# A change to a kernel

A Trainium2 kernel in raw Bass. Each change is traced through the code before it is run; then its result is given, and at the end why.

## The inputs

From the reference program:

~~~python
D_MODEL = 1024
BATCH = 1
SEQ = 256
DEPTH = 2
GRID_W = 64
NA_HEADS = 8
NA_HEAD_DIM = 64
NA_WIDTH = NA_HEADS * NA_HEAD_DIM
NA_WIN_R = 8
NA_WIN_C = 16
DA_HEADS = 4
DA_HEAD_DIM = 64
DA_V_DIM = 2 * DA_HEAD_DIM
DA_WIDTH = DA_HEADS * DA_V_DIM
MIX_WIDTH = NA_WIDTH + DA_WIDTH
IN_COLS = 4 * NA_WIDTH + 4 * DA_WIDTH
Q_BLOCK = 128
T5_BUCKETS = 32
T5_MAX_EXACT = 8
T5_MAX_DIST = 128
NORM_EPS = 1e-6
SUBLN_EPS = 1e-5
N_A_LAYERS = DEPTH // 2
N_B_LAYERS = DEPTH - N_A_LAYERS
POOL_WINDOWS = (2, 4, 8, 16)
N_POOL_GROUPS = len(POOL_WINDOWS)
POOL_GROUP = D_MODEL // N_POOL_GROUPS
HEAD_DIM = 128
N_HEADS = D_MODEL // HEAD_DIM
MOBA_BLOCK = 256
MOBA_TOPK = 3
Q_CHUNK = 64
D_FF = ((8 * D_MODEL // 3 + 255) // 256) * 256
ROPE_THETA = 10000.0
EPS = 1e-6
N_SUBLAYERS = 3
N_MOD = 3 * N_SUBLAYERS
MACARON_WEIGHT = 0.5
_drawn_inputs = setup_inputs
def setup_inputs(seed=0):
    out = dict(first_inputs(seed))
    for name, value in second_inputs(seed + 1).items():
        if name != "x":
            out[name + "_2"] = value
    return out
def setup_inputs(seed=0):
    import zlib
    import numpy as np
    out = dict(_drawn_inputs(seed))
    spreads = {}
    factors = {'norm_g': 5.13,
     'na_rpb': 4.675,
     'subln_g': 8.0,
     'final_g': 4.998,
     'kv_norm_2': 5.571,
     'k_norm_2': 8.0,
     'q_norm_2': 8.0}
    for name, (base, spread) in spreads.items():
        noise = np.random.default_rng([zlib.crc32(name.encode()), seed]).standard_normal(out[name].shape)
        drawn = base * np.exp(spread * noise) if base else spread * noise
        out[name] = __import__('jax').numpy.asarray(drawn.astype(out[name].dtype))
    for name, factor in factors.items():
        out[name] = (out[name] * factor).astype(out[name].dtype)
    return out
~~~

## The kernel

This version passes the check below. Parts that the changes do not touch are left out, as marked.

~~~python
import math
from contextlib import ExitStack
import numpy as np
import concourse.bass as bass
from concourse import mybir
ALU = mybir.AluOpType
ACT = mybir.ActivationFunctionType
AX = mybir.AxisListType
F32 = mybir.dt.float32
F32R = mybir.dt.float32r
P = 128
D = 1024
T = 256
NT = T // P
KC = D // P
DEPTH = 2
# ... lines 17 to 28 stand in the diff
NEG = -1e30
N_VEC = 20
FOLDS = ((0, 1), (2, 3, 4, 5), (6, 7), (8, 9, 10), (11, 12, 13), (14, 15, 16), (17, 18), (19,))
QUAD = 32
QUIET = (("pool", ("up", 0, 1)), ("kv", ("up", 1, 0)))
ADA_RING = 4
# ... lines 35 to 52 left out
IN_GROUPS = (("q", "b"), ("k", "b"), ("v", "b"), ("q", "a"), ("k", "a"), ("v", "a"), ("g", "b"), ("g", "a"))
class Signals:
    def __init__(self, ctx, nc, known):
        self.ctx, self.nc, self.known = ctx, nc, known
        self.sems, self.count, self.seen = {}, {}, {}
    def sem(self, kind):
        if kind not in self.sems:
            self.sems[kind] = self.ctx.enter_context(self.nc.semaphore(kind))
        return self.sems[kind]
    def inc(self, kind, *key):
        self.count[kind] = self.count.get(kind, 0) + 1
        assert (kind, key) not in self.seen, (kind, key)
        self.seen[kind, key] = self.count[kind]
        return self.sem(kind), 1
    def same(self, kind, key, other, other_key):
        self.seen[kind, key] = (other, self.seen[other, other_key])
    def at(self, kind, *key):
        assert not self.known or (kind, key) in self.known, (kind, key)
        value = self.known.get((kind, key), 1)
        if isinstance(value, tuple):
            kind, value = value
        return self.sem(kind), value
# ... lines 75 to 95 left out
        column_groups(("up", layer, i), ffn_in[layer, i],
                      [((g * GC, (g + 1) * GC), (DFF + g * GC, DFF + (g + 1) * GC)) for g in range(NG)])
        row_pairs(("down", layer, i), ffn_out[layer, i])
    for layer in range(DEPTH):
# ... lines 100 to 127 left out
def program(nc, known, x_in, w_in, w_out, ffn_in, ffn_out, pool_w, w_kv, w_q, w_o, ada_w, kv_ada_w,
# ... lines 129 to 134 left out
    HALF_SLOTS = KC // 2
# ... lines 136 to 138 left out
    for layer in range(DEPTH):
# ... lines 140 to 167 left out
        for layer in range(DEPTH):
# ... lines 169 to 174 left out
    with ExitStack() as ctx:
        S = Signals(ctx, nc, known.get("signals", {}))
        job_bank, acc_bank = Banks(known.get("jobs", {})), Banks(known.get("accs", {}))
        def sb(name, shape, dt=F32, where=None):
# ... lines 179 to 192 left out
        ident = sb("ident", [P, P])
# ... lines 194 to 200 left out
        stat = sb("stat", [P, 64])
# ... lines 202 to 209 left out
        ffn_act = hn[:, 1, :].rearrange("p (r t c) -> p r t c", r=2, t=NT)
        with ExitStack() as one:
            qT = {b: sb(f"q{b}T", [P, 4, T], where=one) for b in "ab"}
            kT = {b: sb(f"k{b}T", [P, 4, T], where=one) for b in "ab"}
            vv = {b: sb(f"v{b}", [P, NT, 512], where=one) for b in "ab"}
            gg = {b: sb(f"g{b}", [P, NT, 512], where=one) for b in "ab"}
            lg1 = sb("lg1", [P, 2, NT, T], where=one)
            pr1 = sb("pr1", [P, 4, NT, T], where=one)
            pT1 = sb("pT1", [P, 2, NT, T], where=one)
            bias1 = sb("bias1", [P, BIASES, NT, T], where=one)
# ... lines 220 to 243 left out
        raw_in = [ctx.enter_context(nc.semaphore(f"raw_in{i}")) for i in range(RAW)]
        ada_in = [ctx.enter_context(nc.semaphore(f"ada_in{i}")) for i in range(ADA_RING)]
        bias_in = [ctx.enter_context(nc.semaphore(f"bias_in{i}")) for i in range(BIASES)]
        x_in_sem = [ctx.enter_context(nc.semaphore(f"x_loaded{t}")) for t in range(NT)]
# ... lines 248 to 251 left out
        row_out = {name: ctx.enter_context(nc.semaphore(f"row_out{i}")) for i, name in enumerate(ROWS)}
        row_in = {name: ctx.enter_context(nc.semaphore(f"row_in{i}")) for i, name in enumerate((*ROWS, "final"))}
        stores = [name for steps in ROW_STORES.values() for name in steps.values()]
        half_in = ctx.enter_context(nc.semaphore("first_half_loaded"))
        first_in = ctx.enter_context(nc.semaphore("first_constants_loaded"))
        const_in = ctx.enter_context(nc.semaphore("constants_loaded"))
        late_in = ctx.enter_context(nc.semaphore("late_constants_loaded"))
        mask_in = ctx.enter_context(nc.semaphore("mask_loaded"))
        out_sem = ctx.enter_context(nc.semaphore("out_stored"))
        first_consts = [(ident[:], identity), (gcols[:], norm_cols)]
        consts = [(bcols[:], ada_b_cols),
# ... lines 263 to 268 stand in the diff
            return stat[:, i:i + n]
        NORMS = {"a0": (0, None), "a1": (1, None), "f00": (3, (0, 1)), "pool": (4, (3, 4)),
                 "f01": (5, (6, 7)), "kv": (9, (9, 10)), "f10": (6, (11, 12)), "moba": (7, (14, 15)),
                 "f11": (8, (17, 18))}
        pool_units = set()
        for layer in range(DEPTH):
# ... lines 275 to 306 left out
        def na_stat(h):
            return 4 + 4 * (h % 4)
# ... lines 309 to 315 left out
        def da_stat(h, m):
            return 20 + 4 * (2 * (h % 2) + m)
# ... lines 318 to 329 left out
        def _(sp):
            sp.dma_start(x[:, 0, :], x_in[0:P, :]).then_inc(x_in_sem[0], 16)
            for u in range(NU):
# ... lines 333 to 335 left out
                into = raw[:, u % RAW, :].rearrange("p (k n) -> p k n", k=parts[0].shape[1])
# ... lines 337 to 350 left out
                for j in ada_at(u - 1):
                    if j >= ADA_RING:
                        sp.wait_ge(*S.at("ada_used", j - ADA_RING))
                    part, pair = divmod(j, HALF_SLOTS)
                    w, col = vec_src[part // 2]
                    col += 512 * (part % 2)
                    rows = w[2 * pair * P:(2 * pair + 2) * P, col:col + 512].rearrange("(k p) n -> p k n", p=P)
# ... lines 358 to 371 left out
        def _(pool):
# ... lines 373 to 400 left out
            def rope_keys(g):
                pool.wait_ge(*S.at("kv_copied", g))
                pool.wait_ge(*S.at("trig_ready"))
                for t in range(NT):
                    src = qk[:, t, g * 512:(g + 1) * 512].rearrange("p (h d) -> p h d", d=DH)
# ... lines 406 to 492 left out
        def _(act):
# ... lines 494 to 518 left out
            def stage_second(name, t, scale, shift, part, kind="xT_done"):
# ... lines 520 to 522 left out
                for k in (2 * part, 2 * part + 1):
                    kk = 4 + k
                    block_ = bank(b)[:, k * P:(k + 1) * P]
                    ins = act.activation(block_, block_, ACT.Identity, scale=scale[:, kk:kk + 1],
                                         bias=shift[:, kk:kk + 1] if shift is not None else 0.0)
# ... lines 528 to 539 left out
            def norm(name, last, front=norm_front):
# ... lines 541 to 552 left out
                stat, scaled = front(name, 1)
# ... lines 554 to 557 left out
            def copy_pT(into, b, width, *key):
                act.wait_ge(*S.at("pT_done", *key))
                act.activation(into, bank(b)[:, 0:width], ACT.Copy).then_inc(*S.inc("pT_ready", *key))
            def row_store(name):
# ... lines 562 to 565 left out
                act.activation(mod_lines[:, i % 2, :], bank(job_bank["row", name])[0:KC, 0:P], ACT.Copy).then_inc(
                    *S.inc("row_copied", name))
                act.wait_ge(*S.at("row_copied", name))
                act.dma_start(row_of[name].rearrange("o (k p) -> (o k) p", p=P), mod_lines[:, i % 2, :]).then_inc(
                    row_out[name], 16)
# ... lines 571 to 587 stand in the diff
            act.activation(ccol[:, 1, 0:1], minus_half[:, 0:1], ACT.Exp).then_inc(*S.inc("tables_loaded"))
            def encoder_work(layer, s):
                for what, i in short_work(layer, s):
                    if what == "da_pT":
# ... lines 592 to 600 stand in the diff
                        if i:
                            act.wait_ge(*S.at("sub_squares", layer, i - 1))
                        act.activation(hn[:, :, 512 + i * P:512 + (i + 1) * P],
                                       bank(b)[:, 0:NT * P].rearrange("p (t c) -> p t c", t=NT), ACT.Copy)
# ... lines 605 to 608 left out
                    elif what == "yT":
                        for part in range(2):
                            stage_second(("y", layer), i, subc[:, layer, :], None, part, "yT_done")
                        high_part(("y", layer), i, 1, "yT_done")
                    elif what == "na_scores":
# ... lines 614 to 626 stand in the diff
                act.activation(w_hi[:, 0, 0:UNIT // 2], raw[:, 0, 0:UNIT // 2], ACT.Copy).then_inc(
                    *S.inc("first_hi_ready"))
                act.wait_ge(raw_in[0], 16)
                act.activation(w_hi[:, 0, UNIT // 2:UNIT], raw[:, 0, UNIT // 2:UNIT], ACT.Copy).then_inc(
# ... lines 631 to 642 left out
                for t in range(NT):
                    act.wait_ge(x_in_sem[t], 16)
                    act.activation(hn[:, t, :], x[:, t, :], ACT.Square, accum_out=st(t)).then_inc(
# ... lines 646 to 648 left out
            for layer in range(DEPTH):
# ... lines 650 to 654 left out
                if layer == 0:
# ... lines 656 to 658 left out
                    act.activation(lamt[:, :, 2:4], lamt[:, :, 0:2], ACT.Exp).then_inc(*S.inc("lambda_exp"))
                    load_bias(0)
                    load_bias(1)
                for s in range(32):
                    for g in range(8):
                        if s == group_end(g):
                            what, kind = IN_GROUPS[g]
# ... lines 666 to 669 left out
                            def evacuate(into, fn=ACT.Copy, at=0, scale=1.0):
                                if layer:
                                    return act.activation(into, ps[:, b:b + 2, :], fn, scale=scale)
                                for t in range(NT):
                                    ins = act.activation(into[:, t, :], bank(b + t), fn, scale=st(at + t))
                                return ins
                            if what in "qk":
                                if g:
# ... lines 678 to 684 stand in the diff
                    if column_fill(s):
                        fill(u0 + column_fill(s))
                if layer == DEPTH - 1:
                    act.dma_start(row[:], final_row.broadcast_to([P, D])).then_inc(row_in["final"], 16)
# ... lines 689 to 695 left out
            def final_front(name, t):
                def stat():
                    final_stat(name, t)
                def scaled():
                    act.wait_ge(*S.at("x_ready", "f00", t))
                    act.wait_ge(*S.at("rsqrt_ready", "f00", t))
                    act.activation(hn[:, t, :], hn[:, t, :], ACT.Copy, scale=st(2 + t)).then_inc(
# ... lines 703 to 706 left out
            def final_stat(name, t):
                act.wait_ge(*S.at("x_ready", "fin", t))
                if t:
                    act.wait_ge(*S.at("squares_ready", "f00", 0))
                act.activation(squares_of_x, x[:, t, :], ACT.Square, accum_out=st(t)).then_inc(
                    *S.inc("squares_ready", "fin", t))
                act.wait_ge(*S.at("xg_ready", t))
                act.activation(squares_of_xg, hn[:, t, :], ACT.Square, accum_out=st(2 + t)).then_inc(
                    *S.inc("squares_ready", name, t))
            def copy_kT(s):
                if s in K_T:
                    g = K_T[s]
                    for pair in range(2):
                        act.wait_ge(*S.at("kT_done", g, pair))
                        b = job_bank["kT", g, pair]
                        h0 = 4 * g + 2 * pair
                        act.activation(kvT[:, h0:h0 + 2, :].rearrange("p h c -> p (h c)"), bank(b), ACT.Copy).then_inc(
                            *S.inc("kT_ready", g, pair))
            def ffn(layer, i):
                name = ("up", layer, i)
                u0 = first[name]
                def high_act(g):
                    act.wait_ge(*S.at("actT_done", name, g))
                    b = job_bank["actT", name, g]
                    act.activation(a_hi[:, 2 * g:2 * g + 2, :].rearrange("p k c -> p (k c)"), bank(b),
                                   ACT.Copy).then_inc(*S.inc("a_hi_ready", name, g))
                for s in range(4 * NG):
                    for g in range(NG):
                        if s == group_end(g):
                            act.wait_ge(*S.at("acc_done", name, g, 1))
                            if g:
                                act.wait_ge(*S.at("act_ready", name, g - 1))
                            b = acc_bank[(*name, g)]
                            act.activation(ffn_tanh, ps[:, b:b + 2, 0:GC], ACT.Tanh, scale=0.5).then_inc(
# ... lines 741 to 746 stand in the diff
                        row_store(ROW_STORES[name][s])
                    if name == ("up", 0, 0) and s in (38, 42):
                        row_load(ROW_STORES[name][s - 6], pool_rows[:, (s - 38) // 4, :])
# ... lines 750 to 763 left out
            def pooled_high_half(t, half):
                b = job_bank["mix", t, half]
                act.wait_ge(*S.at("mix_done", t, half))
                act.activation(h_hi[:, 4 * half:4 * half + 4, t * P:(t + 1) * P],
                               bank(b).rearrange("p (k c) -> p k c", k=4), ACT.Copy).then_inc(
# ... lines 769 to 791 left out
            for s in range(16):
# ... lines 793 to 798 left out
                for g in [g for g in range(4) if group_end(g) == s]:
                    act.wait_ge(*S.at("acc_done", "kv", g, 1))
                    b = acc_bank["kv", g]
                    into = (qk if g < 2 else kvv)[:, :, (g % 2) * 512:(g % 2) * 512 + 512]
# ... lines 803 to 829 left out
            def mb_exps(t, c, heads=range(4)):
                rs = mb_stat(t, c)
# ... lines 832 to 885 left out
        def _(dve):
# ... lines 887 to 935 left out
            def ada(j):
                part, pair = divmod(j, HALF_SLOTS)
                dve.wait_ge(ada_in[j % ADA_RING], 16 * (j // ADA_RING + 1))
                acc = bank(ADA_BANK)
                for i in range(2):
                    k = 2 * pair + i
                    src, c = ada_raw[:, j % ADA_RING, i, :], ccol[:, 2, k:k + 1]
# ... lines 943 to 945 left out
                    into = ada_acc[:] if k == KC - 1 else acc
# ... lines 947 to 991 left out
            def stage_first(name, t, scale, shift, kind="xT_done"):
                b = job_bank[kind, name, t, 0]
                dve.wait_ge(*S.at(kind, name, t, 0))
                both = bank(b).rearrange("p (k c) -> p k c", k=4)
# ... lines 996 to 1045 left out
            def first_norm():
# ... lines 1047 to 1070 left out
                dve.tensor_scalar(st(0, NT), st(0, NT), 1.0 / D, EPS, ALU.mult, ALU.add).then_inc(
                    *S.inc("mean_ready", "a0"))
                lows(4)
                dve.wait_ge(*S.at("rsqrt_ready", "a0"))
                dve.tensor_scalar(st(2, NT), st(0, NT), 0.5, None, ALU.mult).then_inc(*S.inc("half_root_ready"))
# ... lines 1076 to 1088 stand in the diff
                for layer in range(DEPTH):
                    link(dve.tensor_tensor(lamr[:, layer, 0:4:2, :], lamr[:, layer, 0:4:2, :],
                                           lamr[:, layer, 1:4:2, :], ALU.mult))
                for layer in range(DEPTH):
                    ins = dve.tensor_reduce(lamt[:, layer, 0:2], lamr[:, layer, 0:4:2, :], AX.X, ALU.add)
# ... lines 1094 to 1109 left out
            def rotary_factors():
                for t in range(NT):
                    dve.wait_ge(*S.at("x_ready", "f01", t))
# ... lines 1113 to 1144 left out
            def encoder_work(layer, s):
                for what, h in short_work(layer, s):
                    if what == "ada_reduce":
                        reduce_vectors(h)
                    elif what == "qkT":
                        q_or_k, kind = IN_GROUPS[h]
                        into = (qT if q_or_k == "q" else kT)[kind]
# ... lines 1152 to 1160 stand in the diff
                            bias_wait(n)
                            if h:
# ... lines 1163 to 1169 stand in the diff
                        for m in range(2):
                            if h:
# ... lines 1172 to 1178 stand in the diff
                        dve.wait_ge(*S.at("exp_ready", "da", layer, h, 0))
                        dve.wait_ge(*S.at("exp_ready", "da", layer, h, 1))
                        link(dve.reciprocal(st(r1, 2), st(r1, 2)))
                        link(dve.scalar_tensor_tensor(out=st(r1, 2), in0=st(r1, 2), scalar=lamt[:, layer, 4:5],
                                                      in1=st(r0, 2), op0=ALU.mult, op1=ALU.mult))
# ... lines 1184 to 1187 left out
                        dve.reciprocal(st(52 + NT * h, NT), st(r0, NT)).then_inc(*S.inc("diff_ready", layer, h))
                    elif what == "na_out":
                        r = stat[:, na_stat(2 * h):na_stat(2 * h) + 8].rearrange("p (j c) -> p c j", c=4)[:, 0:NT, :]
                        dve.wait_ge(*S.at("exp_ready", "na", layer, 2 * h + 1))
                        link(dve.reciprocal(r, r))
                        dve.wait_ge(*S.at("out_done", "na", layer, h))
                        b = job_bank["out", "na", layer, h]
                        pair = hn[:, :, h * 2 * DH_NA:(h + 1) * 2 * DH_NA].rearrange("p t (j d) -> p t j d", j=2)
                        dve.tensor_tensor(pair, bank(b)[:, 0:NT * P].rearrange("p (t j d) -> p t j d", t=NT, j=2),
                                          r.unsqueeze(3).broadcast_to([P, NT, 2, DH_NA]), ALU.mult).then_inc(
                            *S.inc("y_ready", "na", layer, h))
                    elif what == "sub_mean":
                        dve.wait_ge(*S.at("sub_squares", layer, HEADS_DA - 1))
                        dve.tensor_scalar(st(44, NT * HEADS_DA), st(44, NT * HEADS_DA), 1.0 / DV_DA, SUB_EPS,
                                          ALU.mult, ALU.add).then_inc(*S.inc("mean_ready", "sub", layer))
# ... lines 1203 to 1257 left out
                dve.tensor_scalar(x[:, t, :], hn[:, t, :], st(t), None, ALU.mult).then_inc(*S.inc("x_ready", "f00", t))
            def ffn(layer, i):
# ... lines 1260 to 1268 left out
                def gate(g):
# ... lines 1270 to 1275 left out
                    dve.tensor_tensor(ffn_act[:, g % 2], ps[:, b:b + 2, GC:2 * GC], ffn_gate, ALU.mult).then_inc(
# ... lines 1277 to 1296 left out
                d = first["down", layer, i]
                fill(d + 2)
                low_act(NG - 1)
# ... lines 1300 to 1305 stand in the diff
            def gate01(t):
                dve.wait_ge(*S.at("acc_done", ("pool",), t))
                both = bank(acc_bank[("pool",), t], 2)
                dve.wait_ge(row_in["pool"], 16)
                dve.tensor_tensor(both, both, pool_gate, ALU.mult).then_inc(*S.inc("gated01", t))
            def add01(t):
                dve.wait_ge(*S.at("gated01", t))
                dve.tensor_tensor(x[:, t, :], bank(acc_bank[("pool",), t], 2), x[:, t, :], ALU.add).then_inc(
                    *S.inc("x_ready", "f01", t))
            def modulate_half(t, half):
# ... lines 1316 to 1322 left out
                dve.tensor_tensor(hn[:, t, c], hn[:, t, c], pool_rows[:, 1, c], ALU.add).then_inc(
# ... lines 1324 to 1361 left out
            def rope_views(t, c):
                src = bank(acc_bank["q", c] + t).rearrange("p (h d) -> p h d", d=DH)
# ... lines 1364 to 1422 left out
            def mb_logits(t, c, heads=range(4)):
                rs = mb_stat(t, c)
# ... lines 1425 to 1440 left out
            def mb_out(t, c):
                rs = mb_stat(t, c)
# ... lines 1443 to 1503 left out
        def _(pe):
            uses, last_job = [], {b: None for b in JOB_BANKS}
            def job(kind, key, freed):
                b = next(iter(last_job))
                before = last_job.pop(b)
                if before:
                    pe.wait_ge(*S.at(*before))
                last_job[b] = freed
                job_bank[(kind, *key)] = b
                return b
# ... lines 1514 to 1619 left out
            def transpose_half(name, t, half, event, waits=()):
                lhs_wait(waits)
                b = job(event, (name, t, half), ("h_lo_ready", name, t, half))
                src = {"f01": x_hat01, "a0": x}.get(name, hn)
# ... lines 1624 to 1632 left out
            def mix_part(half, to, of):
# ... lines 1634 to 1640 left out
                if of == to:
                    ins.then_inc(*S.inc("mix_done", to, half))
# ... lines 1643 to 1653 left out
            def encoder_work(layer, s):
                for what, h in short_work(layer, s):
                    if what == "ada":
                        fold_sums(h)
                    elif what == "qkT":
                        pe.wait_ge(*S.at("qk_staged", layer, h))
                        for pair in range(2):
                            b = job("qkT", (layer, h, pair), ("qkT_half" if pair == 0 else "qkT_ready", layer, h))
                            for c in range(2):
                                for t in range(NT):
                                    col = (2 * pair + c) * P
# ... lines 1665 to 1710 stand in the diff
                        pe.wait_ge(*S.at("v_ready", layer, "b"))
                        pe.wait_ge(*S.at("pT_ready", *key))
                        b = job("out", key, ("sub_squares", layer, h))
                        for t in range(NT):
                            for c in range(NT):
                                ins = pe.matmul(bank(b)[:, t * P:(t + 1) * P], pT1[:, h % 2, c, t * P:(t + 1) * P],
# ... lines 1717 to 1727 left out
            for layer in range(DEPTH):
# ... lines 1729 to 1739 left out
                def freed(g):
                    what, kind = IN_GROUPS[g]
# ... lines 1742 to 1759 left out
            def keys_T(s):
                if s in K_T:
# ... lines 1762 to 1764 left out
                    for pair in range(2):
                        b = job("kT", (g, pair), ("kT_ready", g, pair))
                        for c in range(2):
                            for t in range(NT):
                                col = g * 512 + (2 * pair + c) * P
                                ins = pe.transpose(bank(b)[:, c * T + t * P:c * T + (t + 1) * P],
                                                   rot[:, t, col:col + P], ident[:])
                        ins.then_inc(*S.inc("kT_done", g, pair))
            def ffn(layer, i, norm_name, gate_vec, after_name):
                name, down = ("up", layer, i), ("down", layer, i)
                def actT(g):
                    pe.wait_ge(*S.at("act_ready", name, g))
# ... lines 1777 to 1784 stand in the diff
                    b = job("row", (row_name,), ("row_copied", row_name))
                    pe.transpose(bank(b)[0:KC, 0:P], mods[:, ROWS[row_name], :], ident[:]).then_inc(
                        *S.inc("row_turned", row_name))
# ... lines 1788 to 1914 left out
            o_half(2, 1)
            del last_job[ADA_BANK]
            norm_T("f11", 0)
# ... lines 1918 to 1923 stand in the diff
    start = np.clip(c - WIN_C // 2, 0, GRID_W - WIN_C)
    dr = r[None, :] - r[:, None] + WIN_R - 1
    dc = c[None, :] - c[:, None] + WIN_C - 1
    inside = (c[None, :] >= start[:, None]) & (c[None, :] < start[:, None] + WIN_C)
    assert rows <= WIN_R
    return dr, np.clip(dc, 0, 2 * WIN_C - 2), inside
def t5_index():
    rel = np.arange(T)[None, :] - np.arange(T)[:, None]
    a = np.abs(rel)
    af = np.maximum(a, 1).astype(np.float32)
    large = 8 + (np.log(af / np.float32(8)) / np.float32(math.log(128 / 8)) * np.float32(8)).astype(np.int32)
    return np.where(rel > 0, 16, 0) + np.where(a < 8, a, np.minimum(large, 15))
# ... lines 1936 to 1944 left out
def kernel(**inputs):
    import concourse.bacc as bacc
    from concourse.bass_utils import run_bass_kernel_spmd
    def get(name):
        return np.ascontiguousarray(np.asarray(inputs[name]))
    def cols(a):
        return np.moveaxis(a.reshape(*a.shape[:-1], KC, P), -1, 0)
    def tiles(a):
# ... lines 1953 to 1964 stand in the diff
        "norm_cols": cols(np.concatenate([get("norm_g"), get("final_g")[None], get("norm_g_2").reshape(6, D),
# ... lines 1966 to 1973 stand in the diff
        "qk_rows": np.broadcast_to(np.stack([get("q_norm_2")[0], get("k_norm_2")]), (P, 2, DH)),
        "pool_cols": cols(get("pool_scale_2")[0]),
        "rope": tiles(np.stack([np.cos(angle), np.sin(angle)]).astype(f32).transpose(1, 0, 2).reshape(T, DH))
        .reshape(P, NT, 2, DH // 2),
        "causal": np.concatenate([np.where(np.arange(n)[None, :] <= np.arange(P)[:, None] + n - P, f32(0), f32(NEG))
# ... lines 1979 to 1993 left out
~~~

## The check

Each version is built for the chip and then run in the instruction-level simulator with its race detector on. The run must end, and the outputs must be finite and agree with the reference within bounds. A version can fail by a data race, a semaphore race, a deadlock, NaN or inf, wrong values, a read of memory that it has not written, or a refusal by the build. The simulator fills memory that was never written with NaN and refuses most reads of bytes that still belong to an earlier tile. The race detector takes semaphore waits and drains, with what follows from them, as order. Queue order serves between TensorE's matmuls and transposes, except in the row-tile case below; on another engine it does not order a compute instruction's write after an earlier compute instruction's read, whatever the distance. It also counts as data races, when nothing orders them, two engines on one PSUM bank and 32-partition quadrant, reads included; two matmuls from different row tiles of one tiling mode into one bank and quadrant; and two Pool instructions in which different Q7 cores both read or both write the same 16 partitions, the cores being counted from each operand's start partition. A wait on an engine's compute instruction covers its earlier compute instructions. Most reads of SBUF or PSUM bytes last written under another tensor's name are refused, padding included.

## Change 1, to the kernel above

~~~diff
--- before.py
+++ after.py
@@ -17,12 +17,15 @@
 HEADS_NA, DH_NA = 8, 64
 HEADS_DA, DV_DA = 4, 128
 GRID_W, WIN_R, WIN_C = 64, 8, 16
+GRID_R = T // GRID_W
+QB = 64
 DFF = 2816
 GC = 256
 NG = DFF // GC
 NH, DH = 8, 128
 UNIT = 2048
 LOW_PIECE = 512
+X_AWAY, X_BACK = 13, 25
 RAW, RING = 6, 4
 BIASES = 2
 EPS, SUB_EPS = 1e-6, 1e-5
@@ -263,6 +266,17 @@
                   (ccol[:, 0, :], c_cols), (subc[:], sub_cols), (poolc[:], pool_cols),
                   (lamr[:], lam_rows), (qk_norm[:], qk_rows), (trig[:], rope)]
         N_FIRST, N_CONST = 16 * len(first_consts), 16 * len(consts)
+        x_rows = nc.dram_tensor("x_rows", (T, D), F32, kind="Internal").ap()
+        x_away = ctx.enter_context(nc.semaphore("x_away"))
+        x_back = ctx.enter_context(nc.semaphore("x_back"))
+        def grid_row(r):
+            return x[r % 2 * GRID_W:(r % 2 + 1) * GRID_W, r // 2, :]
+        k_mix = kT["b"]
+        v_mix = qT["b"].rearrange("p k c -> p (k c)").rearrange("p (m c) -> p m c", m=2)
+        K_NEAR = [(kT["a"], 0), (k_mix, 0), (k_mix, P), (kT["a"], P)]
+        V_NEAR = [vv["a"][:, 0, :], v_mix[:, 0, :], v_mix[:, 1, :], vv["a"][:, 1, :]]
+        def near_bias(i):
+            return bias1[:, i % BIASES].rearrange("p t k -> p (t k)")[:, 0:NT * P].rearrange("p (t k) -> p t k", t=NT)
         def bank(b, n=1):
             return ps[:, b:b + n, :].rearrange("p b c -> p (b c)")
         def st(i, n=1):
@@ -571,17 +585,17 @@
             def row_load(name, into=row):
                 act.wait_ge(row_out[name], 16)
                 act.dma_start(into[:], row_of[name].broadcast_to([P, D])).then_inc(row_in[name], 16)
-            def exps(s, w, rs, *key):
+            def exps(s, w, rs, n, *key):
                 for t in range(NT):
-                    ins = act.activation(pr1[:, w, t, :], lg1[:, s, t, :], ACT.Exp, bias=st(rs + 2 + t), scale=-1.0,
+                    ins = act.activation(pr1[:, w, t, 0:n], lg1[:, s, t, 0:n], ACT.Exp, bias=st(rs + 2 + t), scale=-1.0,
                                          accum_out=st(rs + t))
                 ins.then_inc(*S.inc("exp_ready", *key))
             def load_bias(i):
                 if i >= len(heads_one):
                     return
                 layer, kind, h = heads_one[i]
-                act.dma_start(bias1[:, i % BIASES], na_bias[layer, h] if kind == "na" else t5_bias[h]).then_inc(
-                    bias_in[i % BIASES], 16)
+                into, src = (near_bias(i), na_bias[layer, h]) if kind == "na" else (bias1[:, i % BIASES], t5_bias[h])
+                act.dma_start(into, src).then_inc(bias_in[i % BIASES], 16)
             for into, src in first_consts:
                 act.dma_start(into, src).then_inc(first_in, 16)
             act.wait_ge(*S.at("minus_half_ready"))
@@ -592,9 +606,8 @@
                         key = ("da", layer, i)
                         copy_pT(pT1[:, i % 2].rearrange("p k q -> p (k q)"), job_bank[("pT", *key)], 512, *key)
                     elif what == "na_pT":
-                        for h in (2 * i, 2 * i + 1):
-                            key = ("na", layer, h)
-                            copy_pT(pT1[:, h % 2].rearrange("p k q -> p (k q)"), job_bank[("pT", *key)], 512, *key)
+                        key = ("na", layer, i)
+                        copy_pT(pT1[:, i % 2].rearrange("p k q -> p (k q)"), job_bank[("pT", *key)], 512, *key)
                     elif what == "da_out":
                         act.wait_ge(*S.at("out_done", "da", layer, i))
                         b = job_bank["out", "da", layer, i]
@@ -614,13 +627,13 @@
                         for h in (2 * i, 2 * i + 1):
                             act.wait_ge(*S.at("row_max_ready", "na", layer, h))
                             load_bias(heads_one.index((layer, "na", h)) + BIASES)
-                            exps(h % 2, h % 4, na_stat(h), "na", layer, h)
+                            exps(h % 2, h % 4, na_stat(h), P, "na", layer, h)
                     elif what == "da_scores":
                         for m in range(2):
                             act.wait_ge(*S.at("row_max_ready", "da", layer, i, m))
                             if m:
                                 load_bias(heads_one.index((layer, "da", i)) + BIASES)
-                            exps(m, 2 * (i % 2) + m, da_stat(i, m), "da", layer, i, m)
+                            exps(m, 2 * (i % 2) + m, da_stat(i, m), T, "da", layer, i, m)
             def first_norm():
                 scale, _ = norm_cols_of("a0")
                 act.wait_ge(half_in, 16)
@@ -678,7 +691,18 @@
                                     act.wait_ge(*S.at("qkT_done", layer, {1: 0, 3: 1, 4: 3}[g], 1))
                                 evacuate(qk_stage).then_inc(*S.inc("qk_staged", layer, g))
                             elif what == "v":
-                                evacuate(vv[kind][:]).then_inc(*S.inc("v_ready", layer, kind))
+                                def mix_v(m, t, rows=slice(0, P)):
+                                    return act.activation(v_mix[rows, m, :], bank(b + t)[rows], ACT.Copy,
+                                                          scale=1.0 if layer else stat[rows, t:t + 1])
+                                if kind == "a":
+                                    mix_v(0, 0)
+                                    mix_v(1, 1).then_inc(*S.inc("v_mixed", layer))
+                                ins = evacuate(vv[kind][:])
+                                if kind == "a":
+                                    act.wait_ge(*S.at("v_mixed", layer))
+                                    mix_v(0, 1, slice(0, 32))
+                                    ins = mix_v(1, 0, slice(96, P))
+                                ins.then_inc(*S.inc("v_ready", layer, kind))
                             else:
                                 evacuate(gg[kind][:], ACT.Tanh, 2, 0.5).then_inc(*S.inc("gate_tanh", layer, kind))
                     encoder_work(layer, s)
@@ -741,6 +765,15 @@
                                 *S.inc("tanh_ready", name, g))
                     if s in ACT_T:
                         high_act(ACT_T[s])
+                    if name == ("up", 0, 0) and s == X_AWAY:
+                        for t in range(NT):
+                            act.wait_ge(*S.at("x_ready", "f00", t))
+                            act.dma_start(x_rows[t * P:(t + 1) * P, :], x[:, t, :]).then_inc(x_away, 16)
+                    if name == ("up", 0, 0) and s == X_BACK:
+                        act.wait_ge(x_away, 16 * NT)
+                        for r in range(GRID_R):
+                            act.dma_start(grid_row(r), x_rows.rearrange("(c r) d -> r c d", r=GRID_R)[r]).then_inc(
+                                x_back, 16)
                     if name == ("up", 1, 0):
                         copy_kT(s + 16)
                     if s in ROW_STORES[name]:
@@ -1076,13 +1109,12 @@
                 fill(3)
             def bias_wait(i):
                 dve.wait_ge(bias_in[i % BIASES], 16 * (i // BIASES + 1))
-            def logits(s, rs, i, *key):
-                b = job_bank[("scores", *key)]
+            def logits(s, rs, bias, *key):
+                b, n = job_bank[("scores", *key)], bias.shape[-1]
                 dve.wait_ge(*S.at("scores_done", *key))
                 for t in range(NT):
-                    ins = dve.tensor_tensor_reduce(lg1[:, s, t, :], bank(b)[:, t * T:(t + 1) * T],
-                                                   bias1[:, i % BIASES, t, :], -1.0, 3.0e38, ALU.add, ALU.min,
-                                                   st(rs + 2 + t))
+                    ins = dve.tensor_tensor_reduce(lg1[:, s, t, 0:n], bank(b)[:, t * n:(t + 1) * n], bias[:, t, :], -1.0,
+                                                   3.0e38, ALU.add, ALU.min, st(rs + 2 + t))
                 ins.then_inc(*S.inc("row_max_ready", *key))
             def constants():
                 dve.wait_ge(const_in, N_CONST)
@@ -1152,9 +1184,14 @@
                         for pair in range(2):
                             dve.wait_ge(*S.at("qkT_done", layer, h, pair))
                             b = job_bank["qkT", layer, h, pair]
-                            dve.tensor_scalar(into[:, 2 * pair:2 * pair + 2, :].rearrange("p k c -> p (k c)"), bank(b),
-                                              DH_NA ** -0.5 if q_or_k == "q" else 1.0, None, ALU.mult).then_inc(
-                                *S.inc("qkT_half" if pair == 0 else "qkT_ready", layer, h))
+                            ins = dve.tensor_scalar(into[:, 2 * pair:2 * pair + 2, :].rearrange("p k c -> p (k c)"),
+                                                    bank(b), DH_NA ** -0.5 if q_or_k == "q" else 1.0, None, ALU.mult)
+                            if (q_or_k, kind) == ("k", "a"):
+                                mixed, both = k_mix[:, 2 * pair:2 * pair + 2, :], bank(b).rearrange("p (k c) -> p k c", k=2)
+                                for to, n, at in ((32, 192, 32), (0, 32, P), (P + 96, 32, 96)):
+                                    ins = dve.tensor_scalar(mixed[:, :, to:to + n], both[:, :, at:at + n], 1.0, None,
+                                                            ALU.mult)
+                            ins.then_inc(*S.inc("qkT_half" if pair == 0 else "qkT_ready", layer, h))
                     elif what == "na_scores":
                         for head in (2 * h, 2 * h + 1):
                             n = heads_one.index((layer, "na", head))
@@ -1163,7 +1200,7 @@
                                 dve.wait_ge(*S.at("exp_ready", "na", layer, head - 2))
                             else:
                                 dve.wait_ge(*S.at("exp_ready", "da", layer, HEADS_DA - 1, head))
-                            logits(head % 2, na_stat(head), n, "na", layer, head)
+                            logits(head % 2, na_stat(head), near_bias(n), "na", layer, head)
                     elif what == "da_scores":
                         n = heads_one.index((layer, "da", h))
                         bias_wait(n)
@@ -1172,7 +1209,7 @@
                                 dve.wait_ge(*S.at("exp_ready", "da", layer, h - 1, m))
                             elif layer:
                                 dve.wait_ge(*S.at("exp_ready", "na", layer - 1, HEADS_NA - 2 + m))
-                            logits(m, da_stat(h, m), n, "da", layer, h, m)
+                            logits(m, da_stat(h, m), bias1[:, n % BIASES], "da", layer, h, m)
                     elif what == "diff":
                         w = 2 * (h % 2)
                         r0, r1 = da_stat(h, 0), da_stat(h, 1)
@@ -1300,6 +1337,7 @@
                 fill(d + NG - 1)
             norm("f00", first["up", 0, 0] - 1, final_update)
             ffn(0, 0)
+            dve.wait_ge(x_back, 16 * GRID_R)
             update = add_update(("down", 0, 0), "pool", ("down", 0, 0))
             assert vec_end[4] <= first["down", 0, 0] + 6 and vec_end[7] <= first["pool"] - 1
             u = first["pool"]
@@ -1665,46 +1703,65 @@
                                     ins = pe.transpose(bank(b)[:, c * T + t * P:c * T + (t + 1) * P],
                                                        qk_stage[:, t, col:col + P], ident[:])
                             ins.then_inc(*S.inc("qkT_done", layer, h, pair))
-                    elif what in ("na_scores", "da_scores"):
-                        kind = "a" if what == "na_scores" else "b"
+                    elif what == "da_scores":
                         if h == 0:
-                            pe.wait_ge(*S.at("qkT_ready", layer, 4 if kind == "a" else 1))
-                        keys = [("na", layer, 2 * h + j) if kind == "a" else ("da", layer, h, j) for j in range(2)]
+                            pe.wait_ge(*S.at("qkT_ready", layer, 1))
+                        keys = [("da", layer, h, j) for j in range(2)]
                         b = [job("scores", key, ("row_max_ready", *key)) for key in keys]
                         for t in range(NT):
                             for j in range(2):
                                 rows = slice(j * DH_NA, (j + 1) * DH_NA)
                                 ins = pe.matmul(bank(b[j])[:, t * T:(t + 1) * T],
-                                                qT[kind][rows, h, t * P:(t + 1) * P], kT[kind][rows, h, :],
+                                                qT["b"][rows, h, t * P:(t + 1) * P], kT["b"][rows, h, :],
                                                 start=True, stop=True)
                                 if t == NT - 1:
                                     ins.then_inc(*S.inc("scores_done", *keys[j]))
-                    elif what in ("na_pT", "da_pT"):
-                        for i in range(2 if what == "na_pT" else 1):
-                            if what == "na_pT":
-                                key, w = ("na", layer, 2 * h + i), (2 * h + i) % 4
-                                pe.wait_ge(*S.at("exp_ready", *key))
-                            else:
-                                key, w = ("da", layer, h), 2 * (h % 2)
-                                pe.wait_ge(*S.at("diff_ready", layer, h))
-                            b = job("pT", key, ("pT_ready", *key))
+                    elif what == "na_scores":
+                        if h % 2 == 0:
+                            pe.wait_ge(*S.at("qkT_ready" if h else "qkT_half", layer, 4))
+                        keys = [("na", layer, 2 * h + j) for j in range(2)]
+                        b = [job("scores", key, ("row_max_ready", *key)) for key in keys]
+                        for t in range(NT):
+                            for e in range(2):
+                                keys_of, at = K_NEAR[2 * t + e]
+                                for j in range(2):
+                                    rows = slice(j * DH_NA, (j + 1) * DH_NA)
+                                    ins = pe.matmul(bank(b[j])[e * QB:(e + 1) * QB, t * P:(t + 1) * P],
+                                                    qT["a"][rows, h, t * P + e * QB:t * P + (e + 1) * QB],
+                                                    keys_of[rows, h, at:at + P], start=True, stop=True)
+                                    if t == NT - 1 and e:
+                                        ins.then_inc(*S.inc("scores_done", *keys[j]))
+                    elif what == "da_pT":
+                        key, w = ("da", layer, h), 2 * (h % 2)
+                        pe.wait_ge(*S.at("diff_ready", layer, h))
+                        b = job("pT", key, ("pT_ready", *key))
+                        for t in range(NT):
+                            for c in range(NT):
+                                ins = pe.transpose(bank(b)[:, c * T + t * P:c * T + (t + 1) * P],
+                                                   pr1[:, w, t, c * P:(c + 1) * P], ident[:])
+                        ins.then_inc(*S.inc("pT_done", *key))
+                    elif what == "na_pT":
+                        key = ("na", layer, h)
+                        b = job("pT", key, ("pT_ready", *key))
+                        for j in range(2):
+                            pe.wait_ge(*S.at("exp_ready", "na", layer, 2 * h + j))
                             for t in range(NT):
-                                for c in range(NT):
-                                    ins = pe.transpose(bank(b)[:, c * T + t * P:c * T + (t + 1) * P],
-                                                       pr1[:, w, t, c * P:(c + 1) * P], ident[:])
-                            ins.then_inc(*S.inc("pT_done", *key))
+                                ins = pe.transpose(bank(b)[:, j * T + t * P:j * T + (t + 1) * P],
+                                                   pr1[:, (2 * h + j) % 4, t, 0:P], ident[:])
+                        ins.then_inc(*S.inc("pT_done", *key))
                     elif what == "na_out":
                         pe.wait_ge(*S.at("v_ready", layer, "a"))
                         b = job("out", ("na", layer, h), ("y_ready", "na", layer, h))
+                        pe.wait_ge(*S.at("pT_ready", "na", layer, h))
                         for j in range(2):
                             head = 2 * h + j
-                            pe.wait_ge(*S.at("pT_ready", "na", layer, head))
                             for t in range(NT):
                                 at = t * P + j * DH_NA
-                                for c in range(NT):
-                                    ins = pe.matmul(bank(b)[:, at:at + DH_NA], pT1[:, j, c, t * P:(t + 1) * P],
-                                                    vv["a"][:, c, head * DH_NA:(head + 1) * DH_NA], start=(c == 0),
-                                                    stop=(c == NT - 1))
+                                for e in range(2):
+                                    ins = pe.matmul(bank(b)[e * QB:(e + 1) * QB, at:at + DH_NA],
+                                                    pT1[:, h % 2, j, t * P + e * QB:t * P + (e + 1) * QB],
+                                                    V_NEAR[2 * t + e][:, head * DH_NA:(head + 1) * DH_NA], start=True,
+                                                    stop=True)
                         ins.then_inc(*S.inc("out_done", "na", layer, h))
                     elif what == "da_out":
                         key = ("da", layer, h)
@@ -1777,8 +1834,12 @@
                     b = job("actT", (name, g), ("a_lo_ready", name, g))
                     for t in range(NT):
                         for c in range(2):
-                            ins = pe.transpose(bank(b)[:, c * T + t * P:c * T + (t + 1) * P],
-                                               ffn_act[:, g % 2, t, c * P:(c + 1) * P], ident[:])
+                            into = bank(b)[:, c * T + t * P:c * T + (t + 1) * P]
+                            if name == ("up", 0, 0):
+                                n = P // GRID_R
+                                by_row = bank(b)[:, c * T:(c + 1) * T].rearrange("p (r q) -> p q r", r=GRID_R)
+                                into = by_row[:, t * n:(t + 1) * n, :]
+                            ins = pe.transpose(into, ffn_act[:, g % 2, t, c * P:(c + 1) * P], ident[:])
                     ins.then_inc(*S.inc("actT_done", name, g))
                 def turn_row(row_name):
                     pe.wait_ge(*S.at("mod_ready", ROWS[row_name]))
@@ -1918,6 +1979,12 @@
             o_half(3, 1)
             ffn(1, 1, "f11", 19, "end")
         return {"signals": S.seen, "jobs": job_bank.given, "accs": acc_bank.given}
+def by_columns():
+    c, r = np.divmod(np.arange(T), GRID_R)
+    return r * GRID_W + c
+def slot_keys():
+    s = np.arange(P)
+    return np.stack([s, s + P * (s < 32), s + P * (s < 96), s + P])
 def dense_bias_index():
     rows = T // GRID_W
     r, c = np.divmod(np.arange(T), GRID_W)
@@ -1953,12 +2020,15 @@
         return np.moveaxis(a.reshape(*a.shape[:-2], NT, P, a.shape[-1]), -3, -2)
     dr, dc, inside = dense_bias_index()
     f32 = np.float32
+    order, slots = by_columns(), slot_keys()
+    near = (order[:, None], order[slots[np.arange(T) // QB]])
+    assert inside[near].sum() == inside.sum()
     ada_b = get("ada_b_2").reshape(DEPTH, 9, D)
     inv = (10000.0 ** (-np.arange(0, DH, 2, dtype=np.float64) / DH)).astype(f32)
     angle = (np.arange(T, dtype=f32)[:, None] * inv[None, :]).astype(np.float64)
     lam = np.stack([get(f"lambda_{n}") for n in ("q1", "k1", "q2", "k2")], axis=1)
     arrays = {
-        "x_in": get("x").reshape(T, D),
+        "x_in": get("x").reshape(T, D)[order],
         "w_in": get("w_in"), "w_out": get("w_out"), "ffn_in": get("ffn_w_in_2"), "ffn_out": get("ffn_w_out_2"),
         "pool_w": get("pool_w_2"), "w_kv": get("w_kv_2"), "w_q": get("w_q_2"), "w_o": get("w_o_2"),
         "ada_w": get("ada_w_2"), "kv_ada_w": get("kv_ada_w_2"),
@@ -1966,8 +2036,8 @@
                                           get("kv_norm_2")[None]])),
         "ada_b_cols": cols(np.concatenate([ada_b[0], get("kv_ada_b_2").reshape(2, D), ada_b[1]])),
         "c_cols": cols(get("c_2")[0]),
-        "na_bias": tiles(np.where(inside, get("na_rpb")[:, :, dr, dc], f32(NEG)).astype(f32)),
-        "t5_bias": tiles(np.moveaxis(get("t5_table")[t5_index()], -1, 0)),
+        "na_bias": tiles(np.where(inside[near], get("na_rpb")[:, :, dr[near], dc[near]], f32(NEG)).astype(f32)),
+        "t5_bias": tiles(np.moveaxis(get("t5_table")[t5_index()[order[:, None], order[None, :]]], -1, 0)),
         "lam_rows": np.broadcast_to(lam, (P, *lam.shape)),
         "sub_cols": np.concatenate([np.ones((P, DEPTH, 4), f32),
                                     np.broadcast_to(get("subln_g").T[:, :, None], (P, DEPTH, 4))], axis=2),
~~~

### Trace

1. The diff in order.
 - Constants: GRID_R=4, QB=64, X_AWAY=13, X_BACK=25.
 - Setup: DRAM tensor `x_rows`, semaphores `x_away` and `x_back`, views `k_mix` (kT b), `v_mix` (qT b), K_NEAR, V_NEAR, `near_bias`.
 - ACT: `exps` gets width n; the na bias loads into 256 packed columns; one `na_pT` copy per pair; `mix_v` writes; x goes to DRAM and back.
 - DVE: `logits` takes a bias view; three extra key copies; a wait on `x_back`.
 - PE: na scores and out work on 64-query blocks, na pT on one 128 by 128 transpose per head and t; the `actT` transposes in up(0,0) have a strided output.
 - Host: column order for x and both biases.

2. Does the window fit 128 slots? Position i holds column i//4, row i%4. The window start is clip(c-8,0,48).
 - Block 0 (c 0..15) sees columns 0..22, positions 0..91, inside 0..127.
 - Block 1 (c 16..31) sees columns 8..38, positions 32..155; its slots hold 128..159 for s<32 and 32..127 otherwise.
 - Block 2 sees columns 24..54, positions 96..219; its slots hold 128..223 for s<96, then 96..127.
 - Block 3 sees columns 40..63, positions 160..255, inside 128..255.
 
 The host assert `inside[near].sum() == inside.sum()` therefore holds.

3. Do the device copies build those slots?
 - Keys: `(32, 192, 32)` gives mixed[32:224]=both[32:224]; `(0, 32, P)` gives mixed[0:32]=both[128:160]; `(P+96, 32, 96)` gives mixed[224:256]=both[96:128]. K_NEAR at 0 and at P matches blocks 1 and 2. The three ranges are disjoint and cover 256 columns.
 - Values: v_mix[0] takes tile 0, then rows 0..31 from tile 1. v_mix[1] takes tile 1, then rows 96..127 from tile 0. This agrees.
 - The scale `stat[rows, t:t+1]` is the st(0+t) that `evacuate` uses in layer 0, and 1.0 later.

4. Is the double write in v_mix ordered? `mix_v(1, 1).then_inc(...v_mixed...)` is waited on before the row patches, and that wait covers the earlier mix_v(0,0). The patches start at partitions 0 and 96 with 32 rows each, on both operands. `v_ready` sits on the last patch, so the accumulator banks are not reported finished early.

5. Can kT b and qT b be overwritten while da_scores still reads them?
 - DVE writes k_mix after `qkT_done, layer, 4`, and ACT writes v_mix after the group 5 accumulation. Both waits are on PE, and a PE wait covers earlier PE reads.
 - That suffices if PE issues da_scores 3 before the group 4 transposes. `short_work` and `group_end` are left out, so this placement cannot be read and stays a residual risk.
 - At layer 1, DVE has passed out_done and scores_done of every na pair in layer 0, so reuse in that direction is ordered.

6. Does na_scores start too early? h=0 waits `qkT_half` of group 4, which follows chunks 0 and 1 of kT a and k_mix. h=2 waits `qkT_ready`, covering chunks 2 and 3. qT a was written by DVE earlier on the same engine, so the same wait covers it. The increment moved to the last copy `ins`.

7. PSUM rules for scores. Head j uses rows 64j and bank b[j] only, so each bank sees one row tile. e=0 and e=1 write partitions 0..63 and 64..127, which are column tiles. The Trainium skill's TensorE page takes the column tile from the output start partition, and 0 and 64 are legal. Every matmul is start and stop, so bit clearing loses no partial sum. DVE reads columns 0..255, and both t ranges are written on all 128 partitions before `scores_done` at t=1, e=1.

8. pT and out. Bank columns are j*256+t*128, and one 512-wide copy fills pT1[:, i%2] as (j, q). na_out reads `pT1[:, h % 2, j, t*P+e*QB...]` with V_NEAR[2t+e]; output columns t*128+64j match the DVE view (t j d). Slot reuse now alternates by pair, whereas both slots were formerly rewritten each pair, so the old order covers it. pr1 slots head%4 are freed by the pT_done that ACT waits on, and the last transpose covers both heads. Fewer jobs make each evicted bank's previous job older, so no new cycle appears.

9. Bias buffers. near_bias is 2×128 contiguous columns of the same tensor, and the host array is (L,H,128,2,128). `load_bias(n+2)` still follows `row_max_ready` of n. lg1 and pr1 are written and read over 0:128 for na and 0:256 for da, so no unwritten read arises. t5 is indexed by `order` on both axes.

10. Return to natural order in the activations. For t=1, element 5: q=32+1=33, r=1, column 64+33=97. Its position 133 gives c=33, r=1, token 97. Both t values fill all 256 columns per c. The transposes are fp32, so the pairwise-write warning for 1- and 2-byte transposes does not apply. The output is [128,32,4] against a [128,128] input; whether the builder accepts that shape is not shown, and the Trainium skill does not say. The element count is equal.

11. Return of x. At s=13 ACT waits `x_ready f00` for each t and stores two tiles; at s=25 it waits x_away ≥ 32, the full total of two DMAs. Row r=3 loads x_rows rows 3,7,...,255 into x[64:128, 1, :], which are tokens 192..255. Four loads bring x_back to 64, and DVE waits 64 before `add_update`. Does another reader touch x in between? f00 transposes read hn (`.get(name, hn)`), and the fin squares read x before DVE rewrote it. None is seen. The overwrite also waits for the stores that read x.

12. Does a position-dependent step see column order? The encoder uses only the reindexed biases; up(0,0) applies no per-token factor after its transposes. The down output and x are both natural before pool, rope and the causal mask.

13. No fault follows from the printed lines. The riskiest new access is the reload of x over live SBUF, closed by `act.wait_ge(x_away, 16 * NT)` and `dve.wait_ge(x_back, 16 * GRID_R)`. What remains is the unseen placement of da_scores 3 (a race) and the builder's view of the strided transpose output. The forecast is a pass.

Verdict before the run: it passes the check (chance of passing: 77 in 100).

### Result

The version passed the check. It also gave the right result on a Trainium2 chip.

## Why change 1 passed

A near version failed with a data race:

~~~text
RaceCondition: Single-core race (core 0)
WRITE(qbT) without proper synchronization with prior op WRITE(qbT) which is Activation instruction #83, but this WRITE is only synchronized with Activation instructions through #69.
Prior Instruction I-1548 : ACT Activation out=[dt.float32@qbT_set:[[1024, 128], [1, 512]]] in=[dt.float32@ps_set+1024:[[4096, 128], [1, 512]], 0, dt.float32@stat_set:[[64, 128], [1, 1]], 0] func=ActivationFunctionType.Copy 
Current Instruction I-1550 : ACT Activation out=[dt.float32@qbT_set:[[1024, 32], [1, 512]]] in=[dt.float32@ps_set+1536:[[4096, 32], [1, 512]], 0, dt.float32@stat_set+1:[[64, 32], [1, 1]], 0] func=ActivationFunctionType.Copy 
~~~

From that version to this one:

~~~diff
--- before.py
+++ after.py
@@ -692,10 +692,15 @@
                                 evacuate(qk_stage).then_inc(*S.inc("qk_staged", layer, g))
                             elif what == "v":
+                                def mix_v(m, t, rows=slice(0, P)):
+                                    return act.activation(v_mix[rows, m, :], bank(b + t)[rows], ACT.Copy,
+                                                          scale=1.0 if layer else stat[rows, t:t + 1])
+                                if kind == "a":
+                                    mix_v(0, 0)
+                                    mix_v(1, 1).then_inc(*S.inc("v_mixed", layer))
                                 ins = evacuate(vv[kind][:])
                                 if kind == "a":
-                                    for m, t, rows in ((0, 0, slice(0, P)), (1, 1, slice(0, P)), (0, 1, slice(0, 32)),
-                                                       (1, 0, slice(96, P))):
-                                        ins = act.activation(v_mix[rows, m, :], bank(b + t)[rows], ACT.Copy,
-                                                             scale=1.0 if layer else stat[rows, t:t + 1])
+                                    act.wait_ge(*S.at("v_mixed", layer))
+                                    mix_v(0, 1, slice(0, 32))
+                                    ins = mix_v(1, 0, slice(96, P))
                                 ins.then_inc(*S.inc("v_ready", layer, kind))
                             else:
~~~

`v_mix` is a view of `qT["b"]` built by overlapping ACT writes. `mix_v(0, 0)` fills all 128 partitions of half 0 from tile 0, then `mix_v(0, 1, slice(0, 32))` overwrites partitions 0..31 from tile 1. Half 1 is built the same way, with partitions 96..127 patched. Two writes of the same bytes on ACT need more than queue order in this check.

The near version ran the four writes in one loop with no wait between them. Its message names the pair. I-1548 writes `qbT` on 128 partitions by 512 columns, scaled by `stat_set`. I-1550 writes the first 32 partitions of those columns from the bank 512 words further on, scaled by `stat_set+1`. These are the loop's first and third trips. The write is reported as synchronized only through Activation #69, while the prior one is #83.

The passing version puts `.then_inc(*S.inc("v_mixed", layer))` on `mix_v(1, 1)` and runs `act.wait_ge(*S.at("v_mixed", layer))` before both patches. By the check's rule, a wait on an engine's compute instruction covers its earlier compute instructions, so `mix_v(0, 0)` is ordered too. The `evacuate(vv[kind][:])` between them writes another tensor.

The rule comes from the check and the message. Whether ACT would misorder these writes on a chip was not run for the near version.

The trace in hindsight. The forecast was right. Step 4 decided it: it asks whether the double write is ordered, and closes it with the `v_mixed` wait and the rule that the wait covers the earlier `mix_v(0, 0)`. That is the place where the near version broke.



Step 5 rested on left-out lines for the placement of the last `da_scores` before the group 4 copies; the pass shows no race there in the simulator. Step 10 left open whether the builder takes the strided [128, 32, 4] transpose output; the build accepted it, and the chip result was right. Step 8's claim that fewer jobs bring no new cycle was an argument without the left-out schedule; the run ended, which settles it for this version.

To carry over. When a change assembles a buffer on ScalarE from a full write and a later partial overwrite of the same bytes, look for a semaphore wait on that engine between the two; this check does not take queue order there.
